# A change to a kernel

A Trainium2 kernel in Tile. Each change is traced through the code before it is run; then its result is given, and at the end why.

## The inputs

From the reference program:

~~~python
D_MODEL = 1024
BATCH = 1
SEQ = 1024
DEPTH = 1
CHUNK = 64
Q_BLOCK = 128
MEM_LEN = 256
EPS = 1e-6
MLA_HEADS = 4
MLA_Q_RANK = 256
MLA_KV_RANK = 128
MLA_NOPE = 64
MLA_ROPE = 32
MLA_V = 128
ROPE_THETA = 10000.0
FOX_HEADS = 4
FOX_DIM = 64
CHK_HEADS = 4
CHK_DIM = 64
CHK_LEFT = 8
BAND = (CHK_LEFT + 1) * CHUNK
REL_MAX = 128
REL_SIZE = (CHUNK - 1) + REL_MAX + 1
A_WIDTH = MLA_HEADS * MLA_V
B_WIDTH = FOX_HEADS * FOX_DIM
C_WIDTH = CHK_HEADS * CHK_DIM
MIX_WIDTH = A_WIDTH + B_WIDTH + C_WIDTH
IN_SIZES = (MLA_Q_RANK, MLA_KV_RANK, MLA_ROPE,
            B_WIDTH, B_WIDTH, B_WIDTH, FOX_HEADS,
            C_WIDTH, C_WIDTH, C_WIDTH)
IN_WIDTH = sum(IN_SIZES)
IN_SPLIT_POINTS = tuple(int(v) for v in np.cumsum(IN_SIZES)[:-1])
CROSS_HEADS = 4
CROSS_DIM = 128
CROSS_WIDTH = CROSS_HEADS * CROSS_DIM
FFN_HIDDEN = ((-(-(8 * D_MODEL) // 3) + 255) // 256) * 256
DEPTH_2 = 2
N_A = DEPTH_2 // 2
N_B = DEPTH_2 - N_A
EXPAND = 2
A_WIDTH_2 = EXPAND * D_MODEL
def setup_inputs(seed=0):
    out = dict(first_inputs(seed))
    for name, value in second_inputs(seed + 1).items():
        if name != "x":
            out[name + "_2"] = value
    return out
def setup_inputs(seed=0):
    import zlib
    import numpy as np
    out = dict(_drawn_inputs(seed))
    spreads = {}
    factors = {'norm_cross': 8.0,
     'norm_mem': 8.0,
     'norm_g_2': 4.283,
     'ada_b_2': 3.867,
     'a_scale_2': 3.146,
     'kv_norm_g_2': 8.0,
     'kv_ada_b_2': 8.0,
     'b_sinks_2': 50.548,
     'rel_bias_2': 3.385}
    for name, (base, spread) in spreads.items():
        noise = np.random.default_rng([zlib.crc32(name.encode()), seed]).standard_normal(out[name].shape)
        drawn = base * np.exp(spread * noise) if base else spread * noise
        out[name] = jnp.asarray(drawn.astype(out[name].dtype))
    for name, factor in factors.items():
        out[name] = (out[name] * factor).astype(out[name].dtype)
    return out
~~~

## The kernel

This version passes the check below. Parts that the changes do not touch are left out, as marked.

~~~python
from contextlib import ExitStack, contextmanager, nullcontext
import concourse.bass as bass
import concourse.tile as tile
from concourse import mybir
from concourse._compat import with_exitstack
F32 = mybir.dt.float32
F32R = mybir.dt.float32r
BF16 = mybir.dt.bfloat16
AF = mybir.ActivationFunctionType
ALU = mybir.AluOpType
AX = mybir.AxisListType
PSUM = bass.MemoryType.PSUM
DRAM = bass.MemoryType.DRAM
S = 1024
HW = 512
# ... lines 16 to 29 left out
def run(*gens):
    for g in gens:
        for _ in g:
            pass
def chain(*gens):
    for g in gens:
        yield from g
def weave(main, fill=None, rate=0.0, bg=(), every=1, lower=nullcontext):
    credit, n = 0.0, 0
    bg = list(bg)
# ... lines 40 to 61 left out
def take(g, n):
    for _ in range(n):
        t = next(g, DONE)
        if t is DONE:
            return
        yield t
def mix(main, bg, every=1):
    for n, t in enumerate(main, 1):
# ... lines 70 to 75 stand in the diff
    V, A, G, T = nc.vector, nc.scalar, nc.gpsimd, nc.tensor
    cst = ctx.enter_context(tc.tile_pool(name="cst", bufs=1))
    tmpp = ctx.enter_context(tc.tile_pool(name="tmpp", bufs=3))
    smp = ctx.enter_context(tc.tile_pool(name="smp", bufs=23))
    wp = ctx.enter_context(tc.tile_pool(name="wp", bufs=3))
    dr = ctx.enter_context(tc.tile_pool(name="dr", bufs=1, space=DRAM))
    ps_mm = ctx.enter_context(tc.tile_pool(name="ps_mm", bufs=1, space=PSUM))
    ps_op = ctx.enter_context(tc.tile_pool(name="ps_op", bufs=1, space=PSUM))
    ps_sc = ctx.enter_context(tc.tile_pool(name="ps_sc", bufs=4, space=PSUM))
# ... lines 85 to 87 left out
    def on(name, priority=0):
# ... lines 89 to 92 left out
    def tmp(name="tmp"):
        tmps[0] += 1
        second = tmps[0] % 5 in (1, 3) if lane[0] is None else lane[0] == "fill"
        return tmpp.tile([128, 528], F32, tag="tmp2" if second else "tmp", name=name, bufs=2 if second else 3)
    def mmtile(name="mm"):
        return ps_mm.tile([128, HW], F32, tag="mm", name=name)
    turn = [0]
    def wide(name="wd"):
        turn[0] += 1
        return sctile(name) if turn[0] % 5 else mmtile(name)
    def optile(name="op"):
        return ps_op.tile([128, HW], F32, tag="op", name=name)
    def sctile(name="sc"):
        return ps_sc.tile([128, HW], F32, tag="sc", name=name)
    def tptile(name="tp"):
        return ps_tp.tile([128, HW], F32, tag="tp", name=name)
    def small(w=8, name="sm"):
        if lane[0] == "fill":
            return smp.tile([128, 8], F32, tag="sm2", name=name, bufs=8)[:, :w]
# ... lines 112 to 144 stand in the diff
                (G if pool_split[0] else V).tensor_tensor(out=wl[:, sl], in0=raw[:, sl], in1=wh[:, sl].bitcast(F32),
                                                          op=ALU.subtract)
            wtile[key] = (wh, wl)
            wpos[1] += 1
            load_w(wpos[1] + 2)
    def getw(key):
# ... lines 151 to 157 stand in the diff
        for c in range(2):
            plan(("in_v", b, c), I["w_in_v"][b, c])
    plan("ukv", I["w_ukv"], 768)
    plan("uq", I["w_uq"])
# ... lines 162 to 167 left out
    for f in range(2):
        plan(("o_c", f), I["w_o_c"][f])
    for f in range(4):
        plan(("cq", f), I["w_cq"][f])
# ... lines 172 to 192 stand in the diff
        for s in range(2):
            for e in range(2 if (g, s) == (3, 1) else 1):
                plan(("z", g * 4 + s * 2, e), I["a_w_in"][16 + g * 4 + s * 2])
                plan(("z", g * 4 + s * 2 + 1, e), I["a_w_in"][16 + g * 4 + s * 2 + 1])
# ... lines 197 to 212 left out
    def split(h, l, src):
        A.activation(out=h, in_=src, func=AF.Copy)
        V.tensor_tensor(out=l, in0=src, in1=h.bitcast(F32), op=ALU.subtract)
    def gcopy(out, src):
        G.tensor_scalar(out=out, in0=src.bitcast(F32), scalar1=1.0, scalar2=1.0, op0=ALU.mult, op1=ALU.mult)
# ... lines 218 to 227 left out
    def mm3(ps, wh, wl, xh, xl, start, stop):
        ins = T.matmul(ps, lhsT=wh, rhs=xh, start=start, stop=False)
        for p in list(pins):
            p[0] -= 1
            if p[0] < 0:
                pins.remove(p)
                tc.add_manual_dep(ins.ins, p[1].name, mybir.DependencyInfo(
                    mybir.DependencyClass.NoSync, mybir.DependencyReason.DATA), reason="pin")
        T.matmul(ps, lhsT=wl, rhs=xh, start=False, stop=False)
        T.matmul(ps, lhsT=wh, rhs=xl, start=False, stop=stop)
# ... lines 238 to 240 left out
    ident = cst.tile([128, 128], F32, name="ident")
# ... lines 242 to 246 left out
    ada = cst.tile([128, 64], F32, name="ada")
# ... lines 248 to 251 left out
        def __init__(self, n, width=HW, eng=None, scale=None):
            self.n, self.width, self.eng, self.acc = n, width, eng or V, None
            self.scale = scale
        def add(self, a, i=0):
            kw = {} if self.scale is None else {"scale": self.scale(i)}
            if self.acc is None:
                self.acc = tmpp.tile([128, HW], F32, tag="acc", name="acc", bufs=3)[:, :self.width]
# ... lines 259 to 280 left out
        V.tensor_scalar(out=v, in0=ss, scalar1=1.0 / n, scalar2=eps, op0=ALU.mult, op1=ALU.add)
# ... lines 282 to 284 left out
        G.tensor_tensor(out=r, in0=v, in1=half[:, :v.shape[-1]], op=ALU.pow)
# ... lines 286 to 288 left out
        ps = (mmtile if lane[0] == "fill" else tptile)("spr")[:, :w]
# ... lines 290 to 295 left out
        A.activation(out=o, in_=ps, func=AF.Copy)
# ... lines 297 to 299 left out
        (eng or V).tensor_tensor(out=xn, in0=a, in1=r, op=ALU.mult)
# ... lines 301 to 306 left out
    def g_apply(aps, r, gains, X, shifts=None, k0=0):
        for i, a in enumerate(aps):
            apply_norm(a, r, gains(i), X[0][:, k0 + i, :], X[1][:, k0 + i, :], None if shifts is None else shifts(i))
            yield 0.0
    def order(nf, tail=2):
# ... lines 312 to 316 left out
    def g_dense(wsel, seq, kt, X, evac, ps_of=None, k0=0, first=None):
        first = first or (lambda f: wsel(f)[0])
        for f, hf in seq:
            key, off = wsel(f)
            wh, wl = getw(key)
            ps = (ps_of or wide)()
            Xh, Xl = X[hf]
            for k in range(kt):
                sl = slice(off + k * 128, off + (k + 1) * 128)
                mm3(ps, wh[:, sl], wl[:, sl], Xh[:, k0 + k, :], Xl[:, k0 + k, :], k == 0, k == kt - 1)
                if k == kt - 1:
                    evac(f, hf, ps)
                if k == min(1, kt - 1):
                    ahead(first(f))
                yield 0.65
# ... lines 332 to 334 left out
    d_v = dr.tile([8, 128, 512], F32, name="d_v")
    d_bc = dr.tile([4, 128, 384], F32, name="d_bc")
    d_bs = dr.tile([16, 128, 384], F32, name="d_bs")
# ... lines 338 to 343 stand in the diff
    maskb = afix.tile([128, 3, 128], BF16, name="maskb")
    chunkm = afix.tile([128, 128], F32, name="chunkm")
    yap = yast.enter_context(tc.tile_pool(name="yap", bufs=1, side="right"))
    ya = yap.tile([128, 4, S], F32, name="ya")
    keep = keepst.enter_context(tc.tile_pool(name="keep", bufs=1))
    def keep4(name, dt, rows=128):
# ... lines 350 to 360 left out
    X = [(xp.tile([128, 8, HW], F32R, name=f"xih{hf}"), xp.tile([128, 8, HW], F32R, name=f"xil{hf}"))
# ... lines 362 to 383 left out
        V.tensor_tensor(out=rope[0:64, hs(hf)], in0=rope[0:64, hs(hf)], in1=rx[0:64, hs(hf)], op=ALU.mult)
# ... lines 385 to 401 left out
        for hf in range(2):
# ... lines 403 to 419 left out
        mk = pool.tile([128, 3, 128], F32, name="mk")
        nc.sync.dma_start(out=mk, in_=I["k_masks"])
        oh = pool.tile([96, 2, 384], F32, name="oh")
# ... lines 423 to 428 left out
        A.activation(out=ta[0:4], in_=lf, func=AF.Abs)
        yield 0.0
        V.tensor_copy(out=maskb, in_=mk)
        V.tensor_copy(out=chunkm, in_=mk[:, 1, :])
        A.activation(out=ta[0:4], in_=ta[0:4], func=AF.Exp, scale=-1.0)
# ... lines 434 to 437 left out
        A.activation(out=ta[0:4], in_=ta[0:4], func=AF.Ln, bias=one4)
        bv = pool.tile([4, 384], F32, name="bv")
        V.tensor_copy(out=bv, in_=psb[:4, :384])
        V.tensor_scalar(out=bv, in0=bv, scalar1=psb[:4, 0:1], scalar2=None, op0=ALU.subtract)
        nc.sync.dma_start(out=d_bc, in_=bv.rearrange("h (o t) -> h o t", o=1).to_broadcast([4, 128, 384]))
        yield 0.0
        V.scalar_tensor_tensor(out=ta[0:4], in0=lf, scalar=0.0, in1=ta[0:4], op0=ALU.min, op1=ALU.subtract)
        V.tensor_scalar(out=ta[0:4], in0=ta[0:4], scalar1=-1.0, scalar2=None, op0=ALU.mult)
        V.tensor_tensor_scan(out=lf, data0=one4.to_broadcast([4, S]), data1=ta[0:4], initial=0.0, op0=ALU.mult, op1=ALU.add)
# ... lines 447 to 469 left out
    with tc.tile_pool(name="ring", bufs=1) as ring:
# ... lines 471 to 489 left out
        run(weave(g_dense(inw, [(3, 0), (3, 1)], 8, X, evac_in), bg=[gm], every=2))
    seq = [(f, hf) for f in range(4, 12) for hf in range(2)]
    with tc.tile_pool(name="aset", bufs=1) as aset:
# ... lines 493 to 500 left out
        for i, (ps, o, bias) in enumerate(segs):
# ... lines 502 to 515 left out
        for i, (ps, o, _) in enumerate(segs):
# ... lines 517 to 522 left out
        V.reciprocal(out=sm[:, 0:1], in_=sm[:, 0:1])
        G.tensor_scalar(out=p[:, :K], in0=p[:, :K], scalar1=sm[:, 0:1], scalar2=1.0, op0=ALU.mult, op1=ALU.mult)
    def g_attend(pool, rows, scores, maxes, exps, norm, items_after, live_max, head=None, ptb=2):
        groups, tpend, ppend, pmax, pexp = [], None, None, None, None
        r, u, live = 0, 0, 0
# ... lines 528 to 597 left out
        tiles, bg = {}, [None, None]
# ... lines 599 to 636 left out
        A.activation(out=t[a, :w], in_=ps[b, :w], func=AF.Copy)
        V.tensor_tensor(out=dst, in0=ps[a, :w], in1=t[a, :w], op=ALU.add)
    yb, yc = ya[:, 0:2, :], ya[:, 2:4, :]
    with tc.tile_pool(name="at", bufs=1, side="right") as at:
# ... lines 641 to 766 left out
                    t[seq[i]] = tmpp.tile([128, HW], F32, tag="acc", name="xt", bufs=3)
                    nc.sync.dma_start(out=t[seq[i]], in_=src[:, f, hs(hf)])
            load(0)
            def evac(f, hf, ps):
                load(seq.index((f, hf)) + 1)
                x_ = t.pop((f, hf))
                V.tensor_tensor(out=x_, in0=x_, in1=ps, op=ALU.add)
                nc.sync.dma_start(out=dst[:, f, hs(hf)], in_=x_)
# ... lines 775 to 815 left out
        def scores64(ps, h, qs, ks, more=()):
# ... lines 817 to 888 left out
        def g_fill():
# ... lines 890 to 894 left out
            Y = ysplit()
# ... lines 896 to 901 left out
            Y = ysplit()
# ... lines 903 to 913 left out
        Y = ysplit()
        gy = g_ynorm(yc, 2, 6, Y)
        run(weave(fill, bg=[gy], every=2))
# ... lines 917 to 936 stand in the diff
            self.gate, self.raw = gate, raw
        def __call__(self, f, hf, ps):
            if self.gate is None:
# ... lines 940 to 948 left out
        A.activation(out=X[hf][0][:, f, :], in_=xt(f, hf), func=AF.Copy, scale=gains(f))
        V.scalar_tensor_tensor(out=X[hf][1][:, f, :], in0=xt(f, hf), scalar=gains(f),
                               in1=X[hf][0][:, f, :].bitcast(F32), op0=ALU.mult, op1=ALU.subtract)
    def g_raw_split(hf, gains, X):
        for f in range(8):
            raw_split(f, hf, gains, X)
            yield 0.0
    def g_norm(nm, hf, gains, X, shifts=None):
        r = nm.rstd()
        yield 0.0
        yield from g_apply([xt(k, hf) for k in range(8)], r, gains, X, shifts)
    seqA, seqB = [(f, 0) for f in range(8)], [(f, 1) for f in range(8)]
    owc = lambda f: (("o_c", f // 4), (f % 4) * 256)
    X = [Xtile(), Xtile()]
    gn = lambda i: vc("norm_cross", i)
    res, rq = Residual(eng=G, raw=lambda f, hf: raw_split(f, hf, gn, X)), []
    oc0 = lambda f: ("o_c", 0)
    run(g_dense(owc, seqA, 2, Y, res, wide, first=oc0))
    slack[:] = P_QA
    rq.append(res.nm[0].rstd())
    run(g_dense(owc, seqB, 2, Y, res, wide, first=oc0))
# ... lines 970 to 972 left out
    with tc.tile_pool(name="cr", bufs=1) as cr:
# ... lines 974 to 1024 left out
            def norm(row, st):
                pt, sm = st
                V.reciprocal(out=sm, in_=sm)
                for e in range(2):
                    G.tensor_scalar(out=pt[:, e, :], in0=pt[:, e, :], scalar1=sm[:, e:e + 1], scalar2=1.0,
                                    op0=ALU.mult, op1=ALU.mult)
# ... lines 1031 to 1054 left out
        run(g_dense(cqw, [(0, 0), (1, 0), (0, 1), (1, 1)], 8, X, evac_q, first=lambda f: ("cq", 0)))
# ... lines 1056 to 1064 left out
        res = Residual()
        coA = g_dense(cow[0], seqA, 4, Xo, res, mmtile)
        run(weave(g_cross_half(1, Xo[1]), coA, 0.75))
        run(coA)
# ... lines 1069 to 1084 stand in the diff
            yield 0.0
            yield 0.0
            psb = tptile("psb")
            T.matmul(psb[:16, :384], lhsT=oh[0:32, 384:400], rhs=oh[0:32, 0:384], start=True, stop=True)
            yield 1.0
            bv = mk[0:16, 0:384]
# ... lines 1091 to 1103 stand in the diff
            for k in range(8):
                raw = raws.pop(k)
                if k == 0:
                    tc.keep_in_program_order(
                        V.tensor_scalar(out=acc, in0=raw, scalar1=cact[:, 0:1], scalar2=None, op0=ALU.mult))
                else:
                    V.scalar_tensor_tensor(out=acc, in0=raw, scalar=cact[:, k:k + 1], in1=acc,
# ... lines 1111 to 1175 stand in the diff
            V.scalar_tensor_tensor(out=ada[:, so:so + 8], in0=ada[:, so:so + 8], scalar=1.0, in1=vc(gname, gi, 8),
                                   op0=ALU.add, op1=ALU.mult)
        sums = [(Norm(1024), Norm(1024, eng=G, scale=lambda i: vc("final_norm", i))) for _ in range(2)]
        gg = smp.tile([128, 8], F32, tag="gg", name="gg", bufs=1)
        V.tensor_tensor(out=gg, in0=vc("final_norm", 0, 8), in1=ada[:, 8:16], op=ALU.mult)
        def add_sums(f, hf, ps):
# ... lines 1182 to 1184 left out
        def g_two_norms(hf, Xo, x5):
            slack[:] = P_TB if hf else P_TA
            v = [mean(nm.total(), 1024, e) for nm, e in zip(sums[hf], (EPS, 0.0))]
            V.scalar_tensor_tensor(out=v[1], in0=v[0], scalar=EPS, in1=v[1], op0=ALU.mult, op1=ALU.add)
            r2 = spread(power(v[1]))
            x5.append(power(v[0]))
            yield 0.0
            yield from g_apply([xt(k, hf) for k in range(8)], r2, lambda i: gg[:, i:i + 1], Xo,
                               lambda i: ada[:, i:i + 1])
        def g_x5(hf, x5):
            r1 = spread(x5[hf])
            yield 0.0
            for k in range(8):
# ... lines 1198 to 1207 stand in the diff
        Ph = pl.tile([128, 4, S], F32R, name="Ph")
        Pl = pl.tile([128, 4, S], F32R, name="Pl")
        carry = pl.tile([128, 4, 16], F32, name="carry")
        def evac_u(win, f, hf, ps):
            u = tmp("u")
            if hf == 0:
                V.memset(u[:, 0:16], 0.0)
            else:
                V.tensor_copy(out=u[:, 0:16], in_=carry[:, f, :])
            A.activation(out=u[:, 16:528], in_=ps, func=AF.Copy)
            if hf == 0:
                V.tensor_copy(out=carry[:, f, :], in_=u[:, 512:528])
            src, step, lo = u, 1, 17 - win
            while step < win:
                d = tmp("pd")
                lo += step
                V.tensor_tensor(out=d[:, lo - 1:528], in0=src[:, lo - 1:528], in1=src[:, lo - 1 - step:528 - step],
                                op=ALU.add)
                src = d
                step *= 2
            if hf == 0:
                V.tensor_tensor(out=src[:, 16:16 + win], in0=src[:, 16:16 + win], in1=cnt[:, 0:win], op=ALU.mult)
                V.tensor_scalar(out=src[:, 16:16 + win], in0=src[:, 16:16 + win], scalar1=float(win), scalar2=None,
                                op0=ALU.mult)
            V.scalar_tensor_tensor(out=u[:, 16:528], in0=src[:, 16:528], scalar=1.0 / win, in1=u[:, 16:528],
                                   op0=ALU.mult, op1=ALU.subtract)
            split(Ph[:, f, hs(hf)], Pl[:, f, hs(hf)], u[:, 16:528])
# ... lines 1235 to 1262 left out
        gate = Residual(norm=False, gate=lambda f: ada[:, 16 + f:17 + f])
# ... lines 1264 to 1273 left out
        for g in range(4):
# ... lines 1275 to 1278 left out
            gu = g_dense(lambda f: (("u", g * 4 + f), 0), useq, 8, X, lambda f, hf, ps: evac_u(win, f, hf, ps), wide,
                         first=(lambda f: ("u", 0 if f < 2 else f)) if g == 0 else None)
# ... lines 1281 to 1284 left out
            for s in range(2):
                last = (g, s) == (3, 1)
                Y = [pl.tile([128, 2, 2, HW], F32R, tag=f"Y{e}", name="Y") for e in "hl"]
                for e, halves in enumerate(((0,), (1,)) if last else ((0, 1),)):
# ... lines 1289 to 1291 left out
                    gz = g_dense(lambda f: (("z", g * 4 + s * 2 + f, e), 0), zseq, 8, X, evac_z, wide)
                    gy = chain(g_group(g, s, e, halves, Y),
                               g_aout(g, s, e, [(f, hf) for hf in halves for f in range(8)], Y, rg if last else gate))
# ... lines 1295 to 1301 stand in the diff
    pool_split[0] = True
    kv = ctx.enter_context(tc.tile_pool(name="kv", bufs=1))
    k1 = [kv.tile([128, S], F32R, name=f"k1{i}") for i in range(2)]
# ... lines 1305 to 1311 left out
        A.activation(out=k1[0][0:64, hs(hf)], in_=ps[0:64], func=AF.Copy)
        A.activation(out=k1[1][64:128, hs(hf)], in_=ps[64:128], func=AF.Copy)
        V.tensor_tensor(out=k2[0][0:64, hs(hf)], in0=ps[0:64], in1=k1[0][0:64, hs(hf)].bitcast(F32), op=ALU.subtract)
        V.tensor_tensor(out=k2[1][64:128, hs(hf)], in0=ps[64:128], in1=k1[1][64:128, hs(hf)].bitcast(F32), op=ALU.subtract)
# ... lines 1316 to 1320 left out
        A.activation(out=vt[hf], in_=ps, func=AF.Copy)
    def v_tokens(hf):
        tp = tptile("vtp")
# ... lines 1324 to 1326 left out
        t4 = slice(4 * hf, 4 * hf + 4)
        src = tp.rearrange("p (t h d) -> p t h d", t=4, h=2)
        A.activation(out=vv[:, t4, :, 0:64], in_=src, func=AF.Copy)
        V.tensor_tensor(out=vv[:, t4, :, 64:128], in0=src, in1=vv[:, t4, :, 0:64].bitcast(F32), op=ALU.subtract)
    r[1] = rg.nm[1].rstd()
    kw = lambda f: ("kv_k", 0)
    vw = lambda f: ("kv_v", 0)
# ... lines 1334 to 1340 stand in the diff
        hl = lambda t: (slice(64, 128), slice(0, 64)) if t >= 4 else (slice(0, 64), slice(64, 128))
        def evac_sq(t, hf, ps):
            hi, lo = hl(t)
# ... lines 1344 to 1351 left out
            zs_[t, hf] = tmpp.tile([128, HW], F32, tag="acc", name="zs", bufs=3)
# ... lines 1353 to 1357 left out
        def g_q(t, hf, first=None):
# ... lines 1359 to 1426 left out
            def get():
                if b % 2 == 0:
                    opt["o"] = optile("ops")
                return opt["o"]
# ... lines 1431 to 1452 left out
        gate = Residual(norm=False, gate=lambda f: ada[:, 40 + f:41 + f])
# ... lines 1454 to 1486 left out
                    next(stream)
                bst_load(t + 1)
        stream = g_stream()
# ... lines 1490 to 1496 stand in the diff
        run(g_q(0, 1), g_z(0, 1))
        run(weave(g_attend(sw, [(t, b) for t in range(8) for b in range(8)], s_scores, s_max, s_exp, s_norm, s_items, 4,
                           s_head),
                  stream, 2.0))
        run(stream)
        gate = Residual(gate=lambda f: ada[:, 40 + f:41 + f])
# ... lines 1503 to 1505 left out
        def g_fin(hf):
# ... lines 1507 to 1509 left out
            for k in range(8):
                t = tmp("fo")[:, :HW]
                V.scalar_tensor_tensor(out=t, in0=xt(k, hf), scalar=vc("final_g_2", k), in1=r, op0=ALU.mult, op1=ALU.mult)
                nc.sync.dma_start(out=out[:, k, hs(hf)], in_=t)
                yield 0.0
# ... lines 1515 to 1522 stand in the diff
    f32 = np.float32
    r = {}
    def ft(w, kt=None):
        K, F = w.shape
        return w.reshape(K // 128, 128, F // 128, 128).transpose(2, 1, 0, 3).reshape(F // 128, 128, K)
    def rows(w):
        return w.reshape(-1, 128, w.shape[1])
# ... lines 1530 to 1549 left out
    def several(w, n):
        return w.reshape(-1, n, 128, w.shape[2]).transpose(0, 2, 1, 3).reshape(-1, 128, n * w.shape[2])
    r["w_o_a"] = several(wo[:, :, 0:512], 2)
    r["w_o_b"] = several(wo[:, :, 512:768], 4)
    r["w_o_c"] = several(wo[:, :, 768:1024], 4)
    r["w_cq"] = ft(a["w_cq"][0])
# ... lines 1556 to 1562 stand in the diff
    gw = a["a_w_group_2"][0].reshape(4, 4, 128, 2, 2, 128)
    r["a_w_group"] = gw.transpose(0, 3, 2, 4, 1, 5).reshape(8, 128, 1024)
    r["a_w_out"] = rows(a["a_w_out_2"][0])
    r["w_kv_k"] = ft(a["w_kv_2"][:, :128])[0]
# ... lines 1567 to 1572 left out
    for n, (o, wd) in VCOLS.items():
# ... lines 1574 to 1592 left out
    oh = (np.arange(192)[:, None] == idx[None, :])
# ... lines 1594 to 1604 left out
def kernel(**inputs):
# ... lines 1606 to 1610 left out
    for name, a in _layout(inputs).items():
        arrays[f"in_{name}"] = a
        aps[name] = nc.dram_tensor(f"in_{name}", a.shape, F32, kind="ExternalInput").ap()
# ... lines 1614 to 1616 left out
    res = _run(nc, [arrays], core_ids=[0]).results[0]["out_0"]
    return _np.ascontiguousarray(res.transpose(2, 1, 0).reshape(1, S, 1024))
~~~

## The check

Each version is built for the chip and then run in the instruction-level simulator with its race detector on. The run must end, and the outputs must be finite and agree with the reference within bounds. A version can fail by a data race, a semaphore race, a deadlock, NaN or inf, wrong values, a read of memory that it has not written, or a refusal by the build. The simulator fills memory that was never written with NaN and refuses most reads of bytes that still belong to an earlier tile. Tile gives a tile its slot at its first write; tiles of one tag take their slots in the order in which the code first writes them, while other ready work may be reordered; a deadlock over slots is found when the kernel is built. The race detector takes semaphore waits and drains, with what follows from them, as order. Queue order serves between TensorE's matmuls and transposes, except in the row-tile case below; on another engine it does not order a compute instruction's write after an earlier compute instruction's read, whatever the distance. It also counts as data races, when nothing orders them, two engines on one PSUM bank and 32-partition quadrant, reads included; two matmuls from different row tiles of one tiling mode into one bank and quadrant; and two Pool instructions in which different Q7 cores both read or both write the same 16 partitions, the cores being counted from each operand's start partition. A wait on an engine's compute instruction covers its earlier compute instructions. Most reads of SBUF or PSUM bytes last written under another tensor's name are refused, padding included.

## Change 1, to the kernel above

~~~diff
--- before.py
+++ after.py
@@ -70,6 +70,11 @@
         yield t
         if n % every == 0:
             next(bg, None)
+class Tiles:
+    def __init__(self, tiles):
+        self.t = tiles
+    def __getitem__(self, i):
+        return self.t[i[1]][:, i[2]]
 @with_exitstack
 def tile_net(ctx: ExitStack, tc: tile.TileContext, I: dict, out: bass.AP):
     nc = tc.nc
@@ -112,33 +117,92 @@
         return smp.tile([128, 8], F32, tag="sm", name=name)[:, :w]
     def hs(hf):
         return slice(hf * HW, (hf + 1) * HW)
-    wlist, widx, wraw, wtile = [], {}, {}, {}
-    wpos = [0, 0]
-    wown = {}
-    def plan(key, src, n=1024, own=None):
+    wlist, widx, wraw, wtile, wring = [], {}, {}, {}, []
+    wpos, ring_n, sums = [0, 0], [0, 0], {}
+    rawpool = [None]
+    def plan(key, src, n=1024):
         widx[key] = len(wlist)
-        wlist.append((key, src, n, own))
+        wlist.append((key, src, n, None))
+        ring_n[0] += 1
+        ring_n[1] = 0
+        wring.append(ring_n[0])
+    def plan_fast(name, srcs, n):
+        seq = [(0, "A11")]
+        for i in range(len(srcs)):
+            seq += [(i, o) for o in ("A12", "S2", "S1", "S3")]
+            if i + 1 < len(srcs):
+                seq.append((i + 1, "A11"))
+            seq += [(i, "A22"), (i, "S4")]
+        for i, o in seq:
+            widx[name, i, o] = len(wlist)
+            wlist.append(((name, i, o), srcs[i], n, o))
+            if ring_n[1] == 0:
+                ring_n[0] += 1
+            ring_n[1] = (ring_n[1] + 1) % 2
+            wring.append(ring_n[0])
     def pieces(key):
         return 2 if key in (("in", 0), ("in", 1), ("in", 2)) else 1
+    def load_fast(name, i):
+        if (name, i) in wraw or (name, i, "A11") not in widx:
+            return
+        _, src, n, _ = wlist[widx[name, i, "A11"]]
+        raws = []
+        for e in range(2):
+            raws.append(wp.tile([128, 1024], F32, tag="wraw", name="wraw", bufs=2) if e == 0 else
+                        rawpool[0].tile([128, 1024], F32, tag="sraw", name="sraw", bufs=2))
+            nc.sync.dma_start(out=raws[e][:, :2 * n], in_=src[e])
+        wraw[name, i] = raws
     def load_w(upto):
         while wpos[0] < min(upto, len(wlist)):
-            key, src, n, _ = wlist[wpos[0]]
-            raw = wp.tile([128, 1024], F32, tag="wraw", name="wraw", bufs=2)
-            for i in range(0, n, n // pieces(key)):
-                nc.sync.dma_start(out=raw[:, i:i + n // pieces(key)], in_=src[:, i:i + n // pieces(key)])
-            wraw[key] = raw
+            key, src, n, op = wlist[wpos[0]]
+            if op is not None:
+                if rawpool[0] is None:
+                    return
+                load_fast(*key[:2])
+            else:
+                raw = wp.tile([128, 1024], F32, tag="wraw", name="wraw", bufs=2)
+                for i in range(0, n, n // pieces(key)):
+                    nc.sync.dma_start(out=raw[:, i:i + n // pieces(key)], in_=src[:, i:i + n // pieces(key)])
+                wraw[key] = raw
             wpos[0] += 1
-    pool_split = [False]
+    pool_split, half_tile = [False], [None]
+    def fast_operand(key, n):
+        name, i, o = key
+        r = wraw[name, i]
+        blk = {"A11": r[0][:, :n], "A12": r[0][:, n:2 * n], "A21": r[1][:, :n], "A22": r[1][:, n:2 * n]}
+        def made(what):
+            if (name, i, what) not in sums:
+                a, op, b = {"S1": ("A21", ALU.add, "A22"), "S2": ("S1", ALU.subtract, "A11"),
+                            "S3": ("A11", ALU.subtract, "A21"), "S4": ("A12", ALU.subtract, "S2")}[what]
+                a, b = [made(x) if x in ("S1", "S2") else blk[x] for x in (a, b)]
+                t = rawpool[0].tile([128, HW], F32, tag="ws", name="ws", bufs=4)[:, :n]
+                V.tensor_tensor(out=t, in0=a, in1=b, op=op)
+                sums[name, i, what] = t
+            return sums[name, i, what]
+        return blk[o] if o in blk else made(o)
     def split_w(upto):
         while wpos[1] < min(upto, len(wlist)):
+            key, src, n, op = wlist[wpos[1]]
+            if op is not None and rawpool[0] is None:
+                return
             load_w(wpos[1] + 2)
-            key, src, n, own = wlist[wpos[1]]
+            first = wpos[1] == 0 or wring[wpos[1]] != wring[wpos[1] - 1]
+            if first:
+                half_tile[0] = [wp.tile([128, 1024], F32R, tag=t, name=t) for t in ("wh", "wl")]
+            wh, wl = half_tile[0]
+            if op is not None:
+                o = 0 if first else 512
+                raw = fast_operand(key, n)
+                wh, wl = wh[:, o:o + n], wl[:, o:o + n]
+                A.activation(out=wh, in_=raw, func=AF.Copy)
+                V.tensor_tensor(out=wl, in0=raw, in1=wh.bitcast(F32), op=ALU.subtract)
+                wtile[key] = (wh, wl)
+                wpos[1] += 1
+                if op == "A12":
+                    load_fast(key[0], key[1] + 1)
+                load_w(wpos[1] + 2)
+                continue
             raw = wraw.pop(key)
-            if own is not None:
-                wh, wl = wown[own](), wown[own]()
-            else:
-                wh = wp.tile([128, 1024], F32R, tag="wh", name="wh")
-                wl = wp.tile([128, 1024], F32R, tag="wl", name="wl")
             for i in range(0, n, n // pieces(key)):
                 sl = slice(i, i + n // pieces(key))
                 A.activation(out=wh[:, sl], in_=raw[:, sl], func=AF.Copy)
@@ -151,7 +215,10 @@
         split_w(widx[key] + 1)
         return wtile[key]
     def ahead(key):
-        split_w(widx[key] + 3)
+        i = widx[key]
+        while i < len(wlist) and wring[i] <= wring[widx[key]] + 2:
+            i += 1
+        split_w(i)
     for f in range(12):
         plan(("in", f), I["w_in_f"][f])
     for b in range(2):
@@ -172,21 +239,14 @@
     for e in range(2):
         for f in range(4):
             plan(("co", f, e), I["w_co"][f])
-    NCH = 11
-    def plan_down(c):
-        for jj in range(2):
-            plan(("down", 2 * c + jj), I["w_down"][2 * c + jj])
-    for c in range(NCH):
-        for jj in range(2):
-            j = 2 * c + jj
-            plan(("gate", j), I["w_gu"][j])
-            plan(("up", j), I["w_gu"][22 + j])
-            if j == 20:
-                plan(("down", 18), I["w_down"][18], own="ff")
-        if 1 <= c < NCH - 1:
-            plan_down(c - 1)
-    for j in range(19, 22):
-        plan(("down", j), I["w_down"][j], own="ff" if j < 21 else None)
+    plan(("gate", 0), I["w_gu"][0])
+    plan(("up", 0), I["w_gu"][22])
+    plan_fast("gu", [(I["w_gu"][j], I["w_gu"][22 + j]) for j in range(1, 22)], 512)
+    for c in range(3):
+        plan_fast(f"dn{c}", [(I["w_down_s"][c, f], I["w_down_s"][c, f + 1]) for f in range(0, 8, 2)], 384)
+    for e in range(2):
+        for f in range(4):
+            plan(("dt", f, e), I["w_down_t"][f])
     for g in range(4):
         for f in range(4):
             plan(("u", g * 4 + f), I["a_w_in"][g * 4 + f])
@@ -338,6 +398,9 @@
     d_o = dr.tile([8, 128, S], F32, name="d_o")
     d_x = dr.tile([128, 8, S], F32, name="d_x")
     d_y1 = dr.tile([128, 8, S], F32, name="d_y1")
+    d_h = dr.tile([9, 7, 128, HW], F32, name="d_h")
+    d_ht = dr.tile([4, 2, 128, HW], F32, name="d_ht")
+    NV = 20
     fixst, yast, keepst, xist = [ExitStack() for _ in range(4)]
     afix = fixst.enter_context(tc.tile_pool(name="afix", bufs=1, side="right"))
     bct = afix.tile([128, 4, 256], F32, name="bct")
@@ -917,20 +980,17 @@
         run(gy)
     yast.close()
     fixst.close()
-    xst, xres = ExitStack(), ExitStack()
-    Xp = xst.enter_context(tc.tile_pool(name="Xp", bufs=1, side="right"))
-    xpool = xres.enter_context(tc.tile_pool(name="xpool", bufs=1, side="right"))
-    x = xpool.tile([128, 8, S], F32, name="x")
-    for hf in range(2):
-        for q in range(4):
-            nc.sync.dma_start(out=x[:, 2 * q:2 * q + 2, hs(hf)], in_=d_x[:, 2 * q:2 * q + 2, hs(hf)])
-    slot = [0]
-    def Xtile(i=None):
-        if i is None:
-            i, slot[0] = slot[0] % 2, slot[0] + 1
-        return tuple(Xp.tile([128, 8, HW], F32R, tag=f"X{e}{i}", name=f"X{e}") for e in "hl")
+    ust = ExitStack()
+    up = ust.enter_context(tc.tile_pool(name="up", bufs=1, side="right"))
+    def utile(name, dt=F32R):
+        return up.tile([128, HW], dt, tag="u", name=name, bufs=48)
+    xs = {(k, hf): utile("x", F32) for hf in range(2) for k in range(8)}
+    for (k, hf), t in xs.items():
+        nc.sync.dma_start(out=t, in_=d_x[:, k, hs(hf)])
+    def Xtile():
+        return tuple(Tiles([utile(f"X{e}") for _ in range(8)]) for e in "hl")
     def xt(k, hf):
-        return x[:, k, hs(hf)]
+        return xs[k, hf]
     class Residual:
         def __init__(self, norm=True, gate=None, eng=None, raw=None):
             self.nm = [Norm(1024, eng=eng), Norm(1024, eng=eng)] if norm else None
@@ -1069,16 +1129,24 @@
         X = [Xtile(), None]
         gf = lambda i: vc("norm_ffn", i)
         slack[:] = P_FA
+        def spill(f, hf):
+            nc.sync.dma_start(out=d_x[:, f, hs(hf)], in_=xt(f, hf))
+        for f in range(8):
+            spill(f, 0)
+        res.raw = spill
         rf = [res.nm[0].rstd(), None]
         run(weave(g_dense(cow[1], seqB, 4, Xo, res), bg=[g_raw_split(0, gf, X)], every=4))
         X[1] = Xtile()
         slack[:] = P_FB
         rf[1] = res.nm[1].rstd()
-    with tc.tile_pool(name="ff", bufs=2) as ff:
-        cact = ff.tile([128, 8], F32, name="cact", bufs=1)
+    with tc.tile_pool(name="ff", bufs=1) as ff:
+        rawpool[0] = ff
+        def vtile2(name, dt=F32):
+            return ff.tile([128, HW], dt, tag="v", name=name, bufs=NV)
+        cact = ff.tile([128, 8], F32, name="cact")
         A.activation(out=cact, in_=vc("c_2", 0, 8), func=AF.Silu)
         def g_sliding_bias():
-            oh, mk = [ff.tile([128, 1024], F32, tag="wide", name=n, bufs=6) for n in ("ohs", "mks")]
+            oh, mk = vtile2("ohs"), vtile2("mks")
             nc.sync.dma_start(out=oh[0:32, 0:384], in_=I["k_ohs"])
             nc.sync.dma_start(out=oh[0:32, 384:400], in_=I["rel_bias_2"])
             nc.sync.dma_start(out=mk[0:16, 0:384], in_=I["k_mks"])
@@ -1091,13 +1159,13 @@
             V.tensor_tensor(out=bv, in0=psb[:16, :384], in1=bv, op=ALU.add)
             nc.sync.dma_start(out=d_bs, in_=bv.rearrange("h (o t) -> h o t", o=1).to_broadcast([16, 128, 384]))
             yield 0.0
-        def g_modulation(ch):
-            acc = ff.tile([128, 1024], F32, tag="wide", name="aacc", bufs=6)
+        def g_modulation(ch, h):
+            acc = vtile2("aacc")
             raws = {}
             def load(k):
                 if k < 8:
-                    raws[k] = ff.tile([128, 1024], F32, tag="wide", name="araw", bufs=6)
-                    nc.sync.dma_start(out=raws[k], in_=I["ada_w"][ch, k])
+                    raws[k] = vtile2("araw")
+                    nc.sync.dma_start(out=raws[k], in_=I["ada_w"][ch, k, :, h * HW:(h + 1) * HW])
             load(0)
             load(1)
             yield 0.0
@@ -1111,65 +1179,210 @@
                                            op0=ALU.mult, op1=ALU.add)
                 load(k + 2)
                 yield 0.0
-            for h in range(2):
-                tp = tptile("adt")
-                for j in range(4):
-                    T.transpose(tp[:, j * 128:(j + 1) * 128], acc[:, (4 * h + j) * 128:(4 * h + j + 1) * 128], ident)
-                yield 0.4
-                V.tensor_reduce(out=ada[:, ch * 8 + h * 4:ch * 8 + h * 4 + 4],
-                                in_=tp.rearrange("p (a b) -> p a b", a=4), op=ALU.add, axis=AX.X)
+            tp = tptile("adt")
+            for j in range(4):
+                T.transpose(tp[:, j * 128:(j + 1) * 128], acc[:, j * 128:(j + 1) * 128], ident)
+            yield 0.4
+            V.tensor_reduce(out=ada[:, ch * 8 + h * 4:ch * 8 + h * 4 + 4],
+                            in_=tp.rearrange("p (a b) -> p a b", a=4), op=ALU.add, axis=AX.X)
+            yield 0.0
+        RIGHT = {"A11": "B11", "S2": "T2", "S3": "T3", "A22": "T4", "A12": "B21", "S1": "T1", "S4": "B22"}
+        def right_sums(b, eng):
+            b["T1"], b["T2"] = vtile2("T1"), vtile2("T2")
+            eng.tensor_tensor(out=b["T1"], in0=b["B12"], in1=b["B11"], op=ALU.subtract)
+            eng.tensor_tensor(out=b["T2"], in0=b["B22"], in1=b["T1"], op=ALU.subtract)
+            eng.tensor_tensor(out=b["B12"], in0=b["B22"], in1=b["B12"], op=ALU.subtract)
+            b["T3"] = b.pop("B12")
+        def g_fast(name, npair, nk, R, evac, done=None):
+            bank = {}
+            def product(i, o):
+                wh, wl = getw((name, i, o))
+                if o == "A11":
+                    bank[i, "X"] = sctile("fx")
+                elif o == "A12":
+                    bank[i, "Y"] = mmtile("fy") if i % 2 else optile("fy")
+                elif o == "S1":
+                    bank[i, "Z"] = sctile("fz")
+                b = {"A12": "Y", "S1": "Z", "S4": "Z"}.get(o, "X")
+                ps, new = bank[i, b], o in ("A11", "A12", "S1")
+                rh, rl = R[RIGHT[o]]
+                for k in range(nk):
+                    sl = slice(k * 128, (k + 1) * 128)
+                    T.matmul(ps, lhsT=wh[:, sl], rhs=rh[k], start=new and k == 0, stop=False, skip_group_check=not new)
+                    T.matmul(ps, lhsT=wl[:, sl], rhs=rh[k], start=False, stop=False, skip_group_check=not new)
+                    T.matmul(ps, lhsT=wh[:, sl], rhs=rl[k], start=False, stop=k == nk - 1, skip_group_check=not new)
+                    if k == 0:
+                        ahead((name, i, o))
+                evac(i, o, ps)
+                if o in ("A12", "A22", "S4"):
+                    del bank[i, b]
+                if done is not None:
+                    done(i, o)
+                return 0.65 * nk
+            yield product(0, "A11")
+            for i in range(npair):
+                for o in ("A12", "S2", "S1", "S3"):
+                    yield product(i, o)
+                if i + 1 < npair:
+                    yield product(i + 1, "A11")
+                for o in ("A22", "S4"):
+                    yield product(i, o)
+        def g_gu0(H):
+            sg = {}
+            def evac_g(f, hf, ps):
+                sg[hf] = tmp("sg")[:, :HW]
+                V.tensor_tensor(out=sg[hf], in0=ps, in1=rf[hf], op=ALU.mult)
+                A.activation(out=sg[hf], in_=sg[hf], func=AF.Silu)
+            def evac_u(f, hf, ps):
+                H[hf] = vtile2("H")
+                V.tensor_tensor(out=sg[hf], in0=sg[hf], in1=ps, op=ALU.mult)
+                V.tensor_tensor(out=H[hf], in0=sg[hf], in1=rf[hf], op=ALU.mult)
+            for hf in range(2):
+                yield from g_dense(lambda f: (("gate", 0), 0), [(0, hf)], 8, X, evac_g, wide, first=lambda f: ("gate", 0))
+                yield from g_dense(lambda f: (("up", 0), 0), [(0, hf)], 8, X, evac_u, wide, first=lambda f: ("gate", 0))
+        R = {}
+        def g_operands():
+            def put(o, k, src):
+                h, l = [vtile2("R", F32R) if o == "B22" else utile("R") for _ in range(2)]
+                R.setdefault(o, ([], []))
+                R[o][0].append(h)
+                R[o][1].append(l)
+                split(h, l, src)
+            def norm(k, hf):
+                V.scalar_tensor_tensor(out=xt(k, hf), in0=xt(k, hf), scalar=gf(k), in1=rf[hf], op0=ALU.mult, op1=ALU.mult)
+            bs = [{"B11": xt(k, 0), "B21": xt(k + 4, 0), "B12": xt(k, 1), "B22": xt(k + 4, 1)} for k in range(4)]
+            for k in range(8):
+                norm(k, 0)
+                put("B11" if k < 4 else "B21", k, xt(k, 0))
                 yield 0.0
-        def g_gu(c, H):
-            for jj in range(2):
-                j = 2 * c + jj
-                sg = {}
-                def evac_g(f, hf, ps):
-                    sg[hf] = tmp("sg")[:, :HW]
-                    if j == 0:
-                        V.tensor_tensor(out=sg[hf], in0=ps, in1=rf[hf], op=ALU.mult)
-                    A.activation(out=sg[hf], in_=sg[hf] if j == 0 else ps, func=AF.Silu)
-                def evac_u(f, hf, ps):
-                    V.tensor_tensor(out=sg[hf], in0=sg[hf], in1=ps, op=ALU.mult)
-                    if j == 0:
-                        V.tensor_tensor(out=sg[hf], in0=sg[hf], in1=rf[hf], op=ALU.mult)
-                    split(H[0][:, jj, hf, :], H[1][:, jj, hf, :], sg[hf])
-                for part in ((((0, 0),), ((0, 1),)) if c == 0 else (((0, 0), (0, 1)),)):
-                    yield from g_dense(lambda f: (("gate", j), 0), part, 8, X, evac_g, wide, first=lambda f: ("gate", j))
-                    yield from g_dense(lambda f: (("up", j), 0), part, 8, X, evac_u, wide,
-                                       first=lambda f: ("gate" if c == 0 else "up", j))
-        wown["ff"] = lambda: ff.tile([128, 1024], F32R, tag="wide", name="wown", bufs=6)
-        def g_down(c, seq, evac, n=1):
-            w = [getw(("down", 2 * c + j)) for j in range(2 * n)]
-            for f, hf in seq:
-                sl = slice(f * 128, (f + 1) * 128)
-                ps = wide()
-                for j in range(2 * n):
-                    H = Hs[c + j // 2]
-                    mm3(ps, w[j][0][:, sl], w[j][1][:, sl], H[0][:, j % 2, hf, :], H[1][:, j % 2, hf, :],
-                        j == 0, j == 2 * n - 1)
-                evac(f, hf, ps)
-                ahead(("down", 2 * c + (0 if n == 1 else 2 * n - 1)))
-                yield 1.3 * n
-        def Htile():
-            return (ff.tile([128, 2, 2, HW], F32R, tag="Hh", name="Hh"), ff.tile([128, 2, 2, HW], F32R, tag="Hl", name="Hl"))
+            for k in range(4):
+                norm(k, 1)
+                norm(k + 4, 1)
+                yield 0.0
+                right_sums(bs[k], G)
+                put("T2", k, bs[k]["T2"])
+                yield 0.0
+                put("T1", k, bs[k]["T1"])
+                yield 0.0
+            for k in range(4):
+                put("T3", k, bs[k]["T3"])
+                yield 0.0
+            for k in range(4):
+                G.tensor_tensor(out=bs[k]["B21"], in0=bs[k]["B21"], in1=bs[k]["T2"], op=ALU.subtract)
+                put("T4", k, bs[k]["B21"])
+                yield 0.0
+            for k in range(4):
+                put("B22", k, bs[k]["B22"])
+                yield 0.0
+        BLK = ("B11", "B21", "T2", "T1", "T3", "T4", "B22")
+        hold, Hlast = {}, {}
+        def hidden(j, H):
+            hold[j] = H
+            if j >= 18:
+                for hf in range(2):
+                    nc.sync.dma_start(out=d_ht[j - 18, hf], in_=H[hf])
+            elif j % 2:
+                a, b = hold.pop(j - 1), hold.pop(j)
+                blk = {"B11": a[0], "B12": a[1], "B21": b[0], "B22": b[1]}
+                for n in ("B11", "B21", "B22"):
+                    nc.sync.dma_start(out=d_h[j // 2, BLK.index(n)], in_=blk[n])
+                t4 = vtile2("T4")
+                right_sums(blk, G)
+                G.tensor_tensor(out=t4, in0=blk["B21"], in1=blk["T2"], op=ALU.subtract)
+                blk["T4"] = t4
+                for n in ("T1", "T2", "T3", "T4"):
+                    nc.sync.dma_start(out=d_h[j // 2, BLK.index(n)], in_=blk[n])
+        ev = {}
+        def evac_gu(i, o, ps):
+            if o in ("A11", "S2", "S3"):
+                ev[i, o] = t = tmp("ev")[:, :HW]
+                A.activation(out=t, in_=ps, func=AF.Copy)
+                if o == "S3":
+                    ev[i, "C22"] = c = tmp("c22")[:, :HW]
+                    V.tensor_tensor(out=c, in0=ev.pop((i, "Z")), in1=ev.pop((i, "S3")), op=ALU.add)
+            elif o == "S1":
+                ev[i, "Z"] = ps
+            elif o in ("A12", "S4"):
+                c = ev[i, "g0" if o == "A12" else "g1"] = vtile2("H")
+                V.tensor_tensor(out=c, in0=ps, in1=ev.pop((i, "A11" if o == "A12" else "S2")), op=ALU.add)
+                A.activation(out=c, in_=c, func=AF.Silu)
+                if o == "S4":
+                    G.tensor_tensor(out=c, in0=c, in1=ev.pop((i, "C22")), op=ALU.mult)
+                    hidden(i + 1, [ev.pop((i, "g0")), ev.pop((i, "g1"))])
+            else:
+                V.tensor_tensor(out=ev[i, "g0"], in0=ev[i, "g0"], in1=ps, op=ALU.mult)
+        mods = chain(g_sliding_bias(), *[g_modulation(ch, h) for ch in range(8) for h in range(2)])
+        H0 = [None, None]
+        run(g_raw_split(1, gf, X))
+        gu0 = g_gu0(H0)
+        run(take(gu0, 4))
+        run(weave(gu0, bg=[g_operands()]))
+        hidden(0, H0)
+        run(mix(g_fast("gu", 21, 4, R, evac_gu), mods, 1))
+        run(mods)
+        R.clear()
+        for k, hf in xs:
+            xs[k, hf] = utile("x", F32)
+            nc.sync.dma_start(out=xs[k, hf], in_=d_x[:, k, hs(hf)])
         add = Residual(norm=False)
-        mods = chain(g_sliding_bias(), *[g_modulation(ch) for ch in range(8)])
-        Hs = []
-        for c in range(NCH):
-            Hs.append(Htile())
-            if c == 0:
-                gu = g_gu(c, Hs[c])
-                run(g_raw_split(1, gf, X))
-                run(take(gu, 16))
-                for hf in range(2):
-                    gr = g_apply([xt(k, hf) for k in range(8)], rf[hf], gf, X[hf])
-                    run(weave(take(gu, 16), bg=[gr], every=2))
-                run(gu)
-            else:
-                run(mix(g_gu(c, Hs[c]), mods, 5))
-            if 1 <= c < NCH - 1:
-                run(mix(g_down(c - 1, seqA + seqB, add), mods, 3))
-        run(mods)
+        NSL = 3
+        stage = {}
+        def fetch(c, o):
+            stage[c, o] = []
+            for q in range(NSL):
+                t = vtile2("hr")
+                nc.sync.dma_start(out=t, in_=d_h[c * NSL + q, BLK.index(o)])
+                stage[c, o].append(t)
+        def place(c, o, Rc):
+            Rc[o] = ([], [])
+            for t in stage.pop((c, o)):
+                h, l = [vtile2("R", F32R) if o in ("T1", "B22") else utile("R") for _ in range(2)]
+                split(h, l, t)
+                Rc[o][0].append(h)
+                Rc[o][1].append(l)
+        def evac_dn(i, o, ps):
+            f = 2 * i
+            for k, hf in {"A11": ((f, 0),), "A12": ((f, 0),), "S2": ((f, 1),), "S4": ((f, 1),), "S1": (),
+                          "S3": ((f + 1, 1),), "A22": ((f + 1, 0),)}[o]:
+                V.tensor_tensor(out=xt(k, hf), in0=xt(k, hf), in1=ps, op=ALU.add)
+            if o == "S1":
+                V.tensor_tensor(out=xt(f + 1, 1), in0=xt(f + 1, 1), in1=ps, op=ALU.add)
+        ORD = [RIGHT[o] for o in ("A11", "A12", "S2", "S1", "S3", "A22", "S4")]
+        Rs = [{} for _ in range(3)]
+        fetch(0, ORD[0])
+        fetch(0, ORD[1])
+        for n, b in enumerate(ORD):
+            place(0, b, Rs[0])
+            if n + 2 < 7:
+                fetch(0, ORD[n + 2])
+        Ht = [None, None]
+        def fetch_tail(n):
+            t = vtile2("hr")
+            nc.sync.dma_start(out=t, in_=d_ht[n % 4, n // 4])
+            stage["t", n] = t
+        def place_tail(n):
+            h, l = utile("Ht"), utile("Ht")
+            split(h, l, stage.pop(("t", n)))
+            if Ht[n // 4] is None:
+                Ht[n // 4] = (Tiles([]), Tiles([]))
+            Ht[n // 4][0].t.append(h)
+            Ht[n // 4][1].t.append(l)
+        for c in range(3):
+            def done(i, o, c=c):
+                n = ORD.index(RIGHT[o])
+                if i < 3:
+                    if c < 2 and (i, o) in ((2, "S2"), (2, "S3")):
+                        fetch(c + 1, ORD[0 if o == "S2" else 1])
+                    return
+                if c < 2:
+                    place(c + 1, ORD[n], Rs[c + 1])
+                    if n + 2 < 7:
+                        fetch(c + 1, ORD[n + 2])
+                elif n < 4:
+                    for m in (2 * n, 2 * n + 1):
+                        fetch_tail(m)
+                        place_tail(m)
+            run(g_fast(f"dn{c}", 4, NSL, Rs[c], evac_dn, done))
         V.tensor_tensor(out=ada[:, 0:48], in0=ada[:, 0:48], in1=vc("ada_b_2", 0, 48), op=ALU.add)
         V.tensor_tensor(out=ada[:, 48:64], in0=ada[:, 48:64], in1=vc("kv_ada_b_2", 0, 16), op=ALU.add)
         for (so, gname, gi) in ((8, "norm_g_2", 0), (32, "norm_g_2", 8), (56, "kv_norm_g_2", 0)):
@@ -1198,10 +1411,12 @@
                 V.scalar_tensor_tensor(out=xt(k, hf), in0=xt(k, hf), scalar=vc("final_norm", k), in1=r1,
                                        op0=ALU.mult, op1=ALU.mult)
                 yield 0.0
-        run(g_down(9, seqA, add_sums, 2))
+        tail = [lambda f, e=e: (("dt", f // 2, e), (f % 2) * 512) for e in range(2)]
+        run(g_dense(tail[0], seqA, 4, Ht, add_sums))
         X, x5 = [Xtile(), None], []
-        run(weave(g_down(9, seqB, add_sums, 2), bg=[g_two_norms(0, X[0], x5)]))
+        run(weave(g_dense(tail[1], seqB, 4, Ht, add_sums), bg=[g_two_norms(0, X[0], x5)], every=2))
         X[1] = Xtile()
+        rawpool[0] = None
     with tc.tile_pool(name="pl", bufs=1) as pl:
         cnt = pl.tile([128, 16], F32, name="cnt")
         nc.sync.dma_start(out=cnt, in_=I["k_cnt"])
@@ -1295,7 +1510,7 @@
                     if last and e == 1:
                         r = [rg.nm[0].rstd(), None]
                         run(gz)
-                        XA, XL = Xtile(0), Xtile(1)
+                        XA, XL = Xtile(), Xtile()
                         run(weave(gy, bg=[g_two_inputs(0, r, ((XA, 56, 48), (XL, 32, 24)))]))
                     else:
                         run(gz, gy)
@@ -1334,7 +1549,7 @@
     kw0 = lambda f: "kv_k"
     X = [XA, None]
     run(g_dense(kw, [(0, 0)], 8, X, evac_k, first=kw0), g_dense(vw, [(0, 0)], 8, X, evac_v, first=kw0))
-    XB = Xtile(0)
+    XB = Xtile()
     X = [XL, XB]
     with tc.tile_pool(name="sw", bufs=1) as sw:
         qs_, zs_ = {}, {}
@@ -1490,7 +1705,7 @@
         bst_load(0)
         run(weave(g_q(0, 0, "kv_k"), bg=[g_two_inputs(1, r, ((XB, 56, 48),))]))
         run(g_dense(kw, [(0, 1)], 8, X, evac_k, first=kw0), g_dense(vw, [(0, 1)], 8, X, evac_v, first=kw0))
-        X[1] = XB = Xtile(0)
+        X[1] = XB = Xtile()
         run(weave(g_z(0, 0), bg=[g_two_inputs(1, r, ((XB, 32, 24),))]))
         v_tokens(0)
         v_tokens(1)
@@ -1515,8 +1730,7 @@
         run(g_out(0))
         run(mix(g_out(1), g_fin(0), 4))
         run(g_fin(1))
-    xres.close()
-    xst.close()
+    ust.close()
 def _layout(inp):
     import numpy as np
     a = {k: np.asarray(v) for k, v in inp.items()}
@@ -1556,7 +1770,10 @@
     r["w_ckv"] = ft(a["w_ckv"][0])
     r["w_co"] = several(ft(a["w_co"][0]), 2)
     r["w_gu"] = ft(a["w_gu"][0])
-    r["w_down"] = rows(a["w_down"][0])
+    wd = ft(a["w_down"][0]).reshape(8, 128, 22, 128)
+    r["w_down_s"] = np.stack([np.concatenate([wd[:, :, 6 * c + e:6 * c + 6:2] for e in range(2)], axis=2)
+                              for c in range(3)]).reshape(3, 8, 128, 768)
+    r["w_down_t"] = several(wd[:, :, 18:].reshape(8, 128, 512), 2)
     aw = np.concatenate([a["ada_w_2"][0], a["ada_w_2"][1], a["kv_ada_w_2"]], axis=1)
     r["ada_w"] = aw.reshape(8, 128, 8, 1024).transpose(2, 0, 1, 3)
     r["a_w_in"] = ft(a["a_w_in_2"][0])
~~~

### Trace

1. The hunks, in diff order.
 - `Tiles`: indexing wrapper over a list of [128,512] tiles.
 - Weight planner: `plan_fast`, `wring`, `load_fast`, `fast_operand`. Tags `wraw`, `sraw` (2 x 4 KiB), `ws` (4 x 2 KiB), and halves of the `wh`/`wl` tiles.
 - `ahead`: looks ahead by ring entries instead of keys.
 - Plan list: `gu`, `dn0..2` and `dt` replace gate/up/down, except `("gate", 0)` and `("up", 0)`, which stay.
 - DRAM `d_h` and `d_ht`; `NV = 20`.
 - Right-side pool: tag `u`, `bufs=48`, replaces `Xp` and `xpool`. `xs` has 16 tiles.
 - Cross tail: `spill` writes x back to `d_x`.
 - `ff`: tag `v`, 20 slots. Modulation is done by halves, with `g_fast`, `g_gu0`, `g_operands`, `hidden`, `evac_gu`, reload of x, `fetch`/`place`, `evac_dn` and the tail.
 - Later hunks: `Xtile()` without index, `ust.close()`, and the layout of `w_down_s` and `w_down_t`.

2. Space. Before, the right side held X, 4 x 16 KiB = 65536 bytes per partition, and x, 8 x 1024 x 4 = 32768, together 98304. After, it holds 48 x 2048 = 98304. Before, `ff` held wide 6 x 4096 = 24576 plus Hh and Hl, 2 x 2 x 8192 = 32768, together 57344. After, it holds v 20 x 2048 = 40960, sraw 8192 and ws 8192, together 57344. `cact` is unchanged. No growth, so no space refusal from this.

3. Algebra of `g_fast`. S1=A21+A22, S2=S1-A11, S3=A11-A21, S4=A12-S2. T1=B12-B11, T2=B22-T1, T3=B22-B12, and the code's T4 is B21-T2, the negated form. Bank X collects A11·B11, then S2·T2, S3·T3, A22·T4. Its last value is U3 + A22(B21-T2) = C21. Y is A12·B21, and with the A11 copy it gives C11. Z is S1·T1, which with U3 gives C22. After S4·B22 and with U2 added it gives C12. In `evac_gu`, g0 = silu(C11)·C21 and g1 = silu(C12)·C22, as gate times up requires. The arithmetic closes.

4. Accumulation flags. `start=new and k == 0` clears only on A11, A12 and S1, and each group has its own bank tile. A resumed group (S2 onto X) adds, because the bits stay set after `stop`; the Trainium skill, page "PSUM — Partial Sum Buffer", says last_mm has no observable effect. The reads between are ordered by Tile. Live sc banks at the worst point are X(i), Z(i), X(i+1): three of four. Closed.

5. tmp slots in `evac_gu`. The tags follow count mod 5, so any 5 consecutive calls fit the 2 + 3 slots. Allocation order is S2(i), S3(i), c22(i), A11(i+1), S2(i+1). The sixth, S3(i+1), needs a slot of S2(i)'s tag, and S2(i) was popped in S4(i), earlier in the code. Closed.

6. `Tiles` indexing. `X[hf][0][:, f, :]` gives `self.t[f][:, :]`, shape [128,512]. In `g_fast`, `rh[k]` indexes a plain list of tiles. Both are legal moving operands of 512 columns.

7. Weight data. `load_fast` for gu reads `src[e]` = w_gu[j] and w_gu[22+j], 1024 columns = 2n with n=512. For dn, `w_down_s` rows are 768 = 2·384. Written bytes cover every block read. `fast_operand` computes S2 first, which makes S1 first; S4 reuses S2, and at most three `ws` tiles of a pair are live together with the next pair's. Closed.

8. Slots of tag `u` at entry to `ff`. `xs` holds 16 tiles. `X = [Xtile(), None]` and `X[1] = Xtile()` add 2 x 16 = 32. Total 48, exactly `bufs=48`. So every R tile of `g_operands` in tag `u` must wait for a release.

9. First trips of `g_operands`. After `run(take(gu0, 4))`, X[0] is still needed by the up pass of half 0, so `put("B11", 0, ...)` finds no free slot. Is this a deadlock already? X[0] is released by matmuls later in the code. They need PSUM tiles, `tmp` tiles and, for `H[0]`, a `v` slot. The v tiles written before `H[0]` are T1 and T2 of k=0 and 1; they read xt tiles (T2 also T1) and need no u slot. Other ready work may run ahead of the blocked put, so X[0] and later X[1] are released: 32 slots. Closed.

10. Middle trips. B11, B21, T2 and T1 take 4·4·2 = 32 slots, those of X. x blocks: B11 (`xt(k,0)`, k<4) has its last reader in `right_sums`, so 4 more slots are free. Live: 32 R + B12, B21, B22 of x (12) = 44. T3 puts k=0..2: each takes 2 and frees one B12 tile, leaving 47. T3 at k=3: h makes 48 and l would be the 49th while its source lives. Can anything else be freed? `put("B22", ...)` writes tag `v`, not `u`, and is the last reader of `xt(k+4, 1)`. v load is at most T1 4 + T2 4 + H 2 + R 8 = 18 of 20, so those puts can run ahead and free 4 slots. Closed for T3.

11. Last trips, T4. R now holds B11, B21, T2, T1, T3: 5·4·2 = 40 in u. With all B22, B12 and B11 tiles of x gone, the four sources `bs[k]["B21"]` = `xt(k + 4, 0)` remain: 44. The line is `put("T4", k, bs[k]["B21"])`, with `h, l = [... utile("R") ...]`.
 - k=0: 46, then xt(4,0) free: 45.
 - k=1: 47, then 46.
 - k=2: 48, then 47.
 - k=3: 46 R tiles and xt(7,0) are 47. h takes the 48th. l needs a 49th.
 `split` writes l by `V.tensor_tensor(out=l, in0=src, in1=h.bitcast(F32), ...)`, so xt(7,0) is read by the very instruction that needs the slot. Its release depends on that instruction.

12. Can another u tile be released first? The 46 other R tiles and h are operands of `g_fast("gu", 21, ...)`. The quickest to finish is B11, read by `A11` for every i up to 20, or an operand with the same 21 uses. Pair 0's `A22` reads `R["T4"]`, all k from 0 to 3, both h and l, including the unwritten l. Going past it to A11(20) needs later tiles of `wh`/`wl` (3 slots), first written in code order, and later `sc` banks (4). X(0) is kept by A22(0), and A22(0)'s half of its wh/wl tile is kept too. With each pair's A22 reading `R["T4"]` and so keeping a `wh` tile of the 3 slots, operands of 21 pairs cannot pass. So no R tile is freed. Peak demand is 49 on 48 slots, whatever the schedule.

13. Does the count miss a tile placed elsewhere? Only `o == "B22"` goes to `vtile2`; T1 and T2 sources are in v, but their R copies are in u. Six operands x 4 x 2 = 48 fill the tag alone, so any live x source makes one too many. The finding stands.

14. Remaining places, briefly. `d_x` is spilled before the in-place norm: half 0 by the loop, half 1 by `res.raw = spill`, though where Residual calls raw is left out. `d_h` is indexed up to 8 and BLK up to 6, within [9, 7]. `d_ht` takes j-18 up to 3. In `evac_dn`, X partial sums are added to C11 (P1), C12 (U2), C22 (U3) and C21 (final), Z after S1 to C22 and after S4 to C12: right.

15. Weighing. The arithmetic, banks, tmp slots and space close. The one fault is the last T4 put: its low half needs a u slot that only its own completion can free. This is certain on every schedule and is met at build, before any simulation. The forecast is a slot deadlock. The residual doubt is a release rule of the builder that would let a last reader hand its slot to its own output.

Verdict before the run: it deadlocks (chance of passing: 7 in 100).

### Result

The version deadlocked.

~~~text
DeadlockException: Deadlock detected!
Tile R_8376 (needed by I-8378, InstTensorTensor from kernel.py::275) is waiting for a slot of tag 'u' of pool 'up' (bufs=48); all of that tag's slots are held by R_8148, R_8149, R_8156, R_8157, R_8164, R_8165, R_8175, R_8176, R_8184, R_8185, R_8192, R_8193, R_8200, R_8201, R_8208, R_8209, R_8225, R_8226, R_8232, R_8233, R_8253, R_8254, R_8260, R_8261, R_8277, R_8278, R_8284, R_8285, R_8301, R_8302, R_8311, R_8312, R_8319, R_8320, R_8326, R_8327, R_8333, R_8334, R_8340, R_8341, R_8348, R_8349, R_8356, R_8357, R_8364, R_8365, R_8375, x_6506.
Tile sraw_8825 (needed by I-8826, InstDMACopy from kernel.py::153) is waiting for a slot of tag 'sraw' (without tag= or offset=, a tile's tag is its name) of pool 'ff' (bufs=2); all of that tag's slots are held by sraw_8497, sraw_8654.
Tile wraw_8974 (needed by I-8975, InstDMACopy from kernel.py::153) is waiting for a slot of tag 'wraw' (without tag= or offset=, a tile's tag is its name) of pool 'wp' (bufs=2); all of that tag's slots are held by wraw_8652, wraw_8823.
Tile wh_8732 (needed by I-8736, InstActivation from kernel.py::197) is waiting for a slot of tag 'wh' (without tag= or offset=, a tile's tag is its name) of pool 'wp' (bufs=3); all of that tag's slots are held by wh_8452, wh_8602, wh_8689.
Tile fz_8800 (needed by I-8801, InstMatmult from kernel.py::1211) is waiting for a slot of tag 'sc' of pool 'ps_sc' (bufs=4); all of that tag's slots are held by fx_8395, fx_8523, fx_8685, fz_8640.
Tile ws_8874 (needed by I-8875, InstTensorTensor from kernel.py::179) is waiting for a slot of tag 'ws' (without tag= or offset=, a tile's tag is its name) of pool 'ff' (bufs=4); all of that tag's slots are held by ws_8734, ws_8782, ws_8827, ws_8829.
If the tiles on a line above must be live at the same time, raise bufs= for their tag or give some of them another tag.
  line 1832, in kernel: with tile.TileContext(nc, schedule_with_timeline_sim=True) as tc:
~~~

## Trying a fix

Step 11 found this fault. R_8376 is the low half of the last T4 operand. The message's holders of tag 'u' are 47 R tiles, R_8375 likely the high half, and x_6506, its source. A repair can end x's life before `split`; writing the sum over T2 in tag `v` does.

~~~diff
--- before.py
+++ after.py
@@ -1269,6 +1269,6 @@
                 yield 0.0
             for k in range(4):
-                G.tensor_tensor(out=bs[k]["B21"], in0=bs[k]["B21"], in1=bs[k]["T2"], op=ALU.subtract)
-                put("T4", k, bs[k]["B21"])
+                G.tensor_tensor(out=bs[k]["T2"], in0=bs[k]["B21"], in1=bs[k]["T2"], op=ALU.subtract)
+                put("T4", k, bs[k]["T2"])
                 yield 0.0
             for k in range(4):
~~~

The Pool sum becomes the last reader of `xt(k + 4, 0)`, so the T4 operands need 40 + 8 = 48 slots of `u` and no x tile. T2 is already split and has no later reader; `v` stays at 18 of 20. The down phase counts 46 in `u` and 18 in `v`. What remains is risk from faults the deadlock hid: races, numerical error of the seven-product scheme, or reordering around the full tag. Chance of passing: 77 in 100.

The patched version passed the check.

The run confirms that the deadlock is gone and that the later arithmetic meets the check's bounds; the patched version was not run on a chip. The patch cures the slot shortage and keeps all seven products. It adds one order: the T4 sum overwrites `bs[k]["T2"]`, so it now also waits for that tile's `split`, and T2 lives longer. Tag `u` is left without a spare slot. No other printed place needs the change.

## Why change 1 failed

The rule: a tile takes its slot at its first write, and a slot comes free only after the last use of its tile. An instruction cannot write a new tile into the slot of its own source. Before the change, x lay in `xpool` and the split halves in `Xp` under tags of their own, so neither took slots from the other.

On a chip. The build stops while the instructions are being ordered, so no program exists and nothing reaches a chip.

The trace in hindsight. Right cause. Steps 10 to 13 decided it, and their recount holds. Step 9 is false in "T1 and T2 of k=0 and 1": with one background step per main step, `H[0]` comes after at most 12 of them, of which 8 go to half 0, so only k=0's are placed. That count likely holds, but it rests on the body of `weave`, which is left out. The first result bears step 10 out, since the T3 tiles were placed, and settles step 15's doubt about the last reader's slot. The patched version ran the arithmetic and spills that the deadlock had kept from running, under the race detector, and passed.

To carry over. When operands are rebuilt inside the slot ring that also holds their sources, count the long-lived results plus the source still read by the instruction that writes the last one. If results alone fill `bufs`, the final split cannot get its slot while its source sits in the same ring.
